# A change to a kernel

A Trainium2 kernel in raw Bass. Each change is traced through the code before it is run; then its result is given, and at the end why.

## The inputs

From the reference program:

~~~python
D_MODEL = 1024
BATCH = 1
SEQ = 128
DEPTH = 1
DEC_BATCH = 1
DEC_SEQ = 512
PAST_LEN = 128
GRID_W = 64
RW_HD = 64
RW_W = D_MODEL // 2
RW_HEADS = RW_W // RW_HD
RW_DECAY_LORA = 64
RW_AAA_LORA = 64
RW_GATE_LORA = 128
RW_DECAY_SCALE = 0.606531
RW_LN_EPS = 64e-5
GLA_HEADS = 4
GLA_V_W = D_MODEL - RW_W
GLA_QK_W = GLA_V_W // 2
GLA_DV = GLA_V_W // GLA_HEADS
GLA_DK = GLA_QK_W // GLA_HEADS
GLA_GK_LORA = 16
GLA_GATE_NORM = 16.0
GLA_CHUNK = 32
N_GROUPS = 4
EXPERTS_PER_GROUP = 4
N_EXPERTS = N_GROUPS * EXPERTS_PER_GROUP
D_EXPERT = 256
TOP_K_IN_GROUP = 2
N_MOD = 6
EPS = 1e-6
IN_SPLITS = (RW_W, RW_W, RW_W, RW_DECAY_LORA, RW_DECAY_LORA, RW_AAA_LORA, RW_AAA_LORA, RW_GATE_LORA,
             GLA_QK_W, GLA_QK_W, GLA_V_W, GLA_V_W, GLA_GK_LORA, GLA_GK_LORA)
D_IN = RW_W * 3 + RW_DECAY_LORA * 2 + RW_AAA_LORA * 2 + RW_GATE_LORA + GLA_QK_W * 2 + GLA_V_W * 2 + GLA_GK_LORA * 2
kernel_name = "bidir_rwkv7_gla_hier_moe_prefix_ctx"
~~~

The reference program's inputs, by name, type and shape:

~~~text
x_prompt: float32 [1, 128, 1024]
x_sample: float32 [1, 512, 1024]
state_rwkv: float32 [1, 1, 2, 8, 64, 64]
state_gla: float32 [1, 1, 2, 4, 64, 128]
c: float32 [1, 1024]
c_ctx: float32 [1024]
norm1_g: float32 [1, 1024]
norm2_g: float32 [1, 1024]
w_ada: float32 [1, 1024, 6144]
b_ada: float32 [1, 6144]
w_in: float32 [1, 1024, 3488]
w_out: float32 [1, 1024, 1024]
rw_conv: float32 [1, 3, 3, 1536]
rw_w0: float32 [1, 2, 512]
rw_w2: float32 [1, 2, 64, 512]
rw_a0: float32 [1, 2, 512]
rw_a2: float32 [1, 2, 64, 512]
rw_g2: float32 [1, 128, 512]
rw_k_k: float32 [1, 512]
rw_k_a: float32 [1, 512]
rw_r_k: float32 [1, 8, 64]
rw_ln_w: float32 [1, 512]
rw_ln_b: float32 [1, 512]
gla_gk2: float32 [1, 2, 16, 256]
gla_gk_b: float32 [1, 2, 256]
gla_norm_g: float32 [1, 128]
moe_w_group: float32 [1, 1024, 4]
moe_b_group: float32 [1, 4]
moe_w_expert: float32 [1, 1024, 16]
moe_b_expert: float32 [1, 16]
moe_w1: float32 [1, 16, 1024, 256]
moe_w3: float32 [1, 16, 1024, 256]
moe_w2: float32 [1, 16, 256, 1024]
final_g: float32 [1024]
~~~

## The kernel

This version passes the check below. Parts that the changes do not touch are left out, as marked.

~~~python
import concourse.bass as bass
from concourse import mybir
from contextlib import ExitStack
def trunk_program(nc, x_prompt, x_sample, state_rwkv, state_gla, c, c_ctx, norm1_g, norm2_g, w_ada, b_ada,
                  w_in, w_out, rw_conv, rw_w0, rw_w2, rw_a0, rw_a2, rw_g2, rw_k_k, rw_k_a, rw_r_k,
                  rw_ln_w, rw_ln_b, gla_gk2, gla_gk_b, gla_norm_g, moe_w_group, moe_b_group,
                  moe_w_expert, moe_b_expert, moe_w1, moe_w3, moe_w2, final_g,
                  y_prompt, y_sample, new_state_rwkv, new_state_gla):
    f32 = mybir.dt.float32
    i32 = mybir.dt.int32
    u32 = mybir.dt.uint32
    ALU = mybir.AluOpType
    ACT = mybir.ActivationFunctionType
    AXX = mybir.AxisListType.X
    P = 128
# ... lines 16 to 18 left out
    LAT = x_sample.shape[1]
    NT = (CTX + LAT) // P
    T = CTX + LAT
    GW = 64
    GH = LAT // GW
# ... lines 24 to 52 left out
    with ctx:
        def sb(name, n, parts=P):
            return ctx.enter_context(nc.sbuf_tensor(name, [parts, n], f32))
        def sem(name):
            return ctx.enter_context(nc.semaphore(name))
        SLAB = KT * 512
        RING = 2
        RAWL = (GH + 2) * (GW + 2)
# ... lines 61 to 149 left out
        for d in range(2):
# ... lines 151 to 159 left out
            g.m, g.em, g.pc = ed[:, 0], [ed[:, 1], ed[:, 2]], [ed[:, 3], ed[:, 4]]
# ... lines 161 to 244 left out
        before = lora_b[:, T + 4 * NT * NE:T + 4 * NT * NE + 2 * EPG * EPG]
# ... lines 246 to 270 left out
        filled = sem("filled")
# ... lines 272 to 279 left out
        def unit(n):
            return [("pl", n), ("pc", n)]
# ... lines 282 to 310 left out
        jobs += unit("v0") + turn(11) + rank_jobs("a", 1) + [("pl", "lg")] + [("kl", i) for i in range(RC)] + [("kc",)]
        jobs += unit("v1") + [("L", 0, 0), ("L", 0, 1)] + unit("v2") + [("L", 1, 0), ("L", 1, 1)] + unit("v3")
        jobs += [("bonus",), ("pc", "lg")]
# ... lines 314 to 318 left out
        fill = {"X64": [("gate", 0)], "G": [("yT", 0, 0), ("yT", 0, 1)]}
        for H in range(-1, NS):
            s, l = H + 1, H + 3
            inside = lambda h, js: js if 0 <= h < NS else []
            last = lambda h, key: fill[key] if h == NS - 1 else []
            jobs += inside(s, pair("k", s)) + inside(H, pair("WU", H))
            jobs += inside(s, [("tK", s)] + pair("b", s) + pair("Z8", s) + [("X8t", s)]) + inside(H, pair("G", H)) + last(H, "G")
            jobs += inside(s, [("tB", s), ("tA", s)] + pair("X16", s) + pair("Z16", s)) + inside(H, [("seq", H, 0)])
            jobs += inside(H if H < NS - 2 else -1, [("seq", H, 1)]) + inside(s, [("X16t", s)]) + inside(H, pair("Y", H))
            if H == 1:
                jobs += [("st", 0), ("st", 1), ("s0",), ("mrow",)]
            jobs += inside(s, pair("X32", s) + [("AV", s), ("X32t", s)] + pair("Z32", s)) + inside(l, pair("L", l)) + inside(s, pair("X64", s)) + last(s, "X64")
        for n in range(NT - 1):
            jobs += [("gate", n + 1), ("out", n, 0), ("out", n, 1), ("yT", n + 1, 0), ("yT", n + 1, 1)]
            if n >= 1:
                jobs += [("xT1", n - 1, 0), ("xT1", n - 1, 1)]
            if n == 1:
                jobs += [("rc",)]
            if n >= 2:
                jobs += [("router", n - 2)]
        jobs += [("xT1", NT - 2, 0), ("xT1", NT - 2, 1), ("router", NT - 3), ("router", NT - 2), ("out", NT - 1, 0)]
        jobs += [("rank", 0), ("xT1", NT - 1, 0), ("out", NT - 1, 1), ("xT1", NT - 1, 1), ("router", NT - 1), ("rank", 1)]
        for r in range(NT):
            jobs += [("ids", r)]
            for e in range(NE):
                i = r * NE + e
                if e == 0:
                    jobs += [("xT", i, 0), ("xT", i, 1)]
                jobs += [("ug", i)]
                if e < NE - 1:
                    jobs += [("xT", i + 1, 0), ("xT", i + 1, 1)]
                if e == 0:
                    jobs += [("sw", r)]
                if e > 0:
                    jobs += [("dn", i - 1, 0), ("dn", i - 1, 1)]
                jobs += [("aT", i)]
            jobs += [("dn", i, 0), ("dn", i, 1)]
            jobs += [("sel", r, t, h) for t in range(NT) for h in range(2)]
        J = {k: i for i, k in enumerate(jobs)}
        assert len(J) == len(jobs)
        def bank(key):
            return PS[J[key] % NB]
        def wait_filled(eng, *key):
            eng.wait_ge(filled, J[key] + 1)
        def wait_result(eng, *key):
            eng.wait_ge(drained[J[key] % NB], J[key] // NB + 1)
        slabs = [(("ada", 0), 0), (("ada", 1), 1), (("ada", 2), 0), (("ada", 3), 1), ("qk", 0), ("vg", 1), (("ada", 4), 0),
                 ("og", 0), (("ada", 5), 1), ("r", 1), (("ada", 6), 0), (("ada", 7), 0), ("lora", 0), ("k", 1), (("ada", 8), 0),
                 (("ada", 9), 0), (("ada", 10), 0), (("ada", 11), 0), ("v", 1)]
        NS1 = len(slabs)
        def slab_before(i):
            same = [j for j in range(i) if slabs[j][1] == slabs[i][1]]
            return same[-1] if same else None
        def slab_count(i):
            return len([j for j in range(i + 1) if slabs[j][1] == slabs[i][1]])
        slab_in = [sem(f"slab_in{i}") for i in range(RING)]
        s_small = sem("small_loads")
        s_x = [sem(f"x_load{t}") for t in range(NT)]
        s_rank = sem("low_rank_weights")
        s_const = sem("constants")
        s_ident = sem("identity_ready")
        s_xn = sem("xn_ready")
        s_cond = sem("cond_ready")
        s_g1 = sem("gain1_ready")
        s_adarow = sem("ada_rows")
        s_conv = sem("conv_done")
        s_kk = sem("kk_squares")
        s_tap = sem("first_taps")
        s_slg = sem("gate_inputs_bounded")
        s_prod = sem("bonus_products")
        s_lora = sem("lora_inputs")
        s_lgx = sem("gla_gates_in")
        s_lgt = sem("gla_gates_mid")
        s_wx = sem("decay_in")
        s_wm = sem("decay_mid")
        s_cl = sem("decay_cumsums")
        s_dve = sem("vector_steps")
        s_act = sem("scalar_steps")
        s_pool = sem("pool_steps")
        block = ctx.enter_context(nc.Block())
        def steps(eng, chain):
            count = {}
            def tell(ins, s):
                count[s.name] = count.get(s.name, 0) + 1
                ins.then_inc(s, 1)
                eng.wait_ge(s, count[s.name])
            def own(ins):
                tell(ins, chain)
            def out_of(ins, *key):
                ins.then_inc(drained[J[key] % NB], 1)
                eng.wait_ge(drained[J[key] % NB], J[key] // NB + 1)
            return own, tell, out_of
        s_turn = sem("array_half_done")
        s_eps = sem("epsilons")
        s_ogx = sem("og_bounded")
        s_xnr = sem("x_normalised")
        s_hT = [sem(f"h_columns{j}") for j in range(2)]
        COLS = [(0, 2, 4), (1, 3, 5, 7, 6)]
        COLS_DONE = [(1, 0), (0, 0), (1, 1), (0, 1), (1, 2), (1, 3), (0, 2), (1, 4)]
        s_bon = sem("bonus_inputs")
        s_gz = sem("gla_zero_states")
        s_g2 = sem("adaln_complete")
        s_zero_src = sem("zero_rows_ready")
        s_zd = sem("zero_rows_stored")
        s_blk = [sem(f"block_rows_stored{d}") for d in range(2)]
        s_L = [sem(f"blocks_in{d}") for d in range(2)]
        s_sub = [sem(f"blocks_inverted{d}") for d in range(2)]
        s_back = [sem(f"inverse_blocks_stored{d}") for d in range(2)]
        s_inv = [sem(f"inverse_in{d}") for d in range(2)]
        MCUR = [0] + [(p - 1) % 2 for p in range(1, NT)]
        lgkT = kk_b[:, 0:T]
        def adarow(n):
            return adarow_b[:, (n % 2) * 512:(n % 2) * 512 + 512]
        rt_v, at_ = {}, 0
        for nme, shp in (("hg", (NT, NG)), ("mg", (NT,)), ("gd", (NT, NG)), ("ge", (NT, NG)), ("beaten", (NT, NR)),
                         ("m", (NT,)), ("m1", (NT,)), ("m2", (NT,)), ("E", (NT,)), ("w1", (NT,)), ("w2", (NT,)), ("o1", (NT, NE)), ("o2", (NT, NE)), ("rk", (2 * NT,)),
                         ("ps", (2 * NT,)), ("in", (2 * NT,)), ("ib", (2 * NT,)), ("mc", (1,))):
            n_ = 1
            for z in shp:
                n_ *= z
            v_ = a2_sb[:, at_:at_ + n_]
            if len(shp) == 2:
                v_ = v_.rearrange("p (t n) -> p t n", t=shp[0])
            if len(shp) == 3:
                v_ = v_.rearrange("p (t n m) -> p t n m", t=shp[0], n=shp[1])
            rt_v[nme] = v_
            at_ += n_
        first_ids = maskD[:, 0:NT * NE].rearrange("p (t n) -> p t n", t=NT)
        second_ids = maskD[:, NT * NE:2 * NT * NE].rearrange("p (t n) -> p t n", t=NT)
        LAST = {("ada", n): ("ada", n) for n in range(2 * NMOD)}
        LAST.update({"qk": ("pc", "g1"), "vg": ("vg", NT - 1), "og": ("og", NT - 1), "r": ("pc", f"r{RC - 1}"),
                     "k": ("pc", f"k{RC - 1}"), "v": ("pc", f"v{RC - 1}"), "lora": ("pc", "la")})
        s_wlg = sem("gate_weights_in")
        s_lgl = sem("latent_gate_inputs")
        s_condt = sem("condition_columns")
        s_lgk = sem("gla_gate_weights")
# ... lines 455 to 481 left out
        s_gout = sem("gla_states_out")
        s_wo = sem("head_norm_and_gate_weights")
        s_wr = sem("routing_weights")
        s_wrg = sem("routing_weights_times_gain")
        s_fg = sem("final_gain_loaded")
        s_mcol = sem("late_condition_columns_ready")
        s_mrow = sem("late_condition_rows_stored")
        s_ga1 = sem("residual_gain_in")
        s_h2g = sem("h2_gain_and_shift_in")
        s_ga2 = sem("expert_gain_in")
        s_wout = sem("w_out_loaded")
        s_rwdone = sem("rwkv_done")
        s_y = sem("head_norm_stats")
        s_yr = sem("head_norm_rstd")
        s_ya = sem("rwkv_rows")
        s_xt = sem("x_again")
        s_x1 = sem("x1_rows")
        s_x1r = sem("x1_rstd")
        s_h2 = sem("h2_rows")
        s_rg = sem("router_in")
        s_rex = sem("router_exps")
        s_sg = sem("gate_exps")
        s_ac = sem("expert_acts")
        s_w13 = [sem(f"w13_in{i}") for i in range(WSLOTS)]
        s_w2 = [sem(f"w2_in{i}") for i in range(WSLOTS)]
        s_h2d = sem("h2_stored")
        s_tri = sem("routing_constants")
        s_pick = sem("picks_ready")
        s_most = sem("largest_count_ready")
        s_oh = sem("slot_onehots")
        s_shw = sem("shift_times_routing_weights")
        s_x1h = sem("last_x1_rows_half_ready")
        s_idx = sem("slot_tokens_ready")
        s_xg = [sem(f"gathered{i}") for i in range(3)]
        s_ys = [sem(f"expert_rows_stored{i}") for i in range(2)]
        s_pw = sem("pick_weights_ready")
        s_gain = sem("slot_gains_half_ready")
        s_own = sem("own_slots_ready")
        s_yrow = sem("expert_rows_ready")
        s_yg = [sem(f"expert_rows_in{t}") for t in range(NT)]
        s_pos = sem("pick_slots_ready")
        s_finr = sem("final_rstd")
        s_yout = sem("y_out")
        s_ydma = sem("y_stored")
        def step(h):
            p, d = divmod(h, 2)
            return p, d, segs[d], PAIRS[p][d]
        def first(p, d):
            return d == 0 if p == 0 else p < NT - p
        def rounds(eng, body):
            n = []
            def count_known():
                eng.wait_ge(s_most, 1)
                n.append(eng.value_load(most[0:1, 0:1], min_val=0, max_val=T))
            def further(r):
                with eng.If(n[0] > r * P):
                    body(r, None)
                    if r + 1 < NT:
                        further(r + 1)
            body(0, count_known)
            further(1)
        def chunk(d, k):
            return k if d == 0 else 1 - k
        def bc(ap, axis, n):
            v = ap.unsqueeze(axis)
# ... lines 547 to 552 stand in the diff
            dst = {"r": rT, "k": kT, "v": vT}[n[0]][:, c_ % RC]
            lat = r[:, 0:RAWL].rearrange("p (y x) -> p y x", x=GW + 2)
            return c_, dst, lat, r[:, RAWL:RAW], dst[:, P:T].rearrange("p (y x) -> p y x", x=GW)
        def tap(c_, i, j):
            q = vcv + (3 * i + j) * 3 * RC + c_
            return vec[:, q:q + 1]
        w_in_v = w_in[0].rearrange("(k p) n -> p k n", p=P)
        w_out_v = w_out[0].rearrange("(k p) n -> p k n", p=P)
        w_ada_v = w_ada[0].rearrange("(k p) n -> p k n", p=P)
        def slab_dmas(sp, i):
            what, s = slabs[i]
            if isinstance(what, tuple):
                n = what[1]
                sp.dma_start(ring[:, s], w_ada_v[:, :, n * 512:(n + 1) * 512]).then_inc(slab_in[s], 16)
                return
            lo, n = {"qk": (oQG, 512), "vg": (oVG, 512), "og": (oOG, 512), "r": (oR, 512),
                     "k": (oK, 512), "v": (oV, 512), "lora": (oLW, 256)}[what]
            sp.dma_start(ring[:, s, :, 0:n], w_in_v[:, :, lo:lo + n]).then_inc(slab_in[s], 16)
        @block.sync
        def _(sp):
            rows1 = [(b_ada[0].rearrange("(r c) -> r c", c=P), NMOD * KT), (norm1_g[0].rearrange("(r c) -> r c", c=P), KT),
                     (norm2_g[0].rearrange("(r c) -> r c", c=P), KT),
                     (rw_w0[0].rearrange("d (r c) -> (d r) c", c=P), 2 * RC), (rw_a0[0].rearrange("d (r c) -> (d r) c", c=P), 2 * RC),
                     (rw_k_k[0].rearrange("(r c) -> r c", c=P), RC), (rw_k_a[0].rearrange("(r c) -> r c", c=P), RC),
                     (rw_r_k[0].rearrange("(r a) c -> r (a c)", a=2), RC), (gla_gk_b[0].rearrange("d (r c) -> (d r) c", c=P), 2 * GC)]
            at = 0
            for src, n in rows1:
                sp.dma_start(region1[at:at + n, 0:P], src).then_inc(s_small, 16)
                at += n
            sp.dma_start(region1[0:NV2, P:2 * P], rw_conv[0].rearrange("i j (r c) -> (i j r) c", c=P)).then_inc(s_small, 16)
            sp.dma_start(region1[0:KT, 2 * P:3 * P], c_ctx.rearrange("(r c) -> r c", c=P)).then_inc(s_small, 16)
            sp.dma_start(region1[KT:2 * KT, 2 * P:3 * P], c[0].rearrange("(r c) -> r c", c=P)).then_inc(s_small, 16)
            for i in range(RING):
                slab_dmas(sp, i)
            for i in range(RING, NS1):
                if i == 2 * RING:
                    sp.dma_start(w_lgk, w_in_v[:, :, oLGK:oLGK + 2 * GKL]).then_inc(s_lgk, 16)
                    sp.wait_ge(s_zero_src, 1)
                    for q in range(4):
                        for d in range(2):
                            sp.dma_start(gk2_sb[(2 * q + d) * GKL:(2 * q + d + 1) * GKL, d], gla_gk2[0, d]).then_inc(s_lgk, 16)
                if i == 3 * RING:
                    sp.dma_start(w2_sb[:, :], rw_w2[0].rearrange("d k n -> (d k) n")).then_inc(s_rank, 16)
                    sp.dma_start(a2_sb[:, :], rw_a2[0].rearrange("d k n -> (d k) n")).then_inc(s_rank, 16)
                    sp.wait_ge(s_zero_src, 1)
                    for n in range(2):
                        sp.dma_start(inv_dram[n].rearrange("(p x) -> p x", p=P), cl_b[:, 0:2 * NH * HS // P]).then_inc(s_zd, 16)
                    sp.dma_start(ys_dram[LE * P:NE * P, :].rearrange("(p a) (b n) -> p (a b) n", a=NE - LE, n=512),
                                 bc(cl_b[:, 0:512], 1, 2 * (NE - LE))).then_inc(s_zd, 16)
                if slabs[i][0] == ("ada", 8):
                    wait_filled(sp, "gkv", NT - 1, 1)
                    sp.dma_start(region2[:, 2 * RAW:2 * RAW + (KT - 1) * P].rearrange("p (k n) -> p k n", k=KT - 1),
                                 w_in_v[:, 0:KT - 1, oLW + 2 * P:oLW + 3 * P]).then_inc(s_wlg, 16)
                    sp.dma_start(w_lg[KT - 1], w_in_v[:, KT - 1, oLW + 2 * P:oLW + 3 * P]).then_inc(s_wlg, 16)
                wait_filled(sp, *LAST[slabs[slab_before(i)][0]])
                slab_dmas(sp, i)
            def inverse_back(h):
                p, d, g, t = step(h)
                mine = slice(64 * d, 64 * d + 64)
                sp.wait_ge(s_sub[d], p + 1)
                if h == 0:
                    sp.wait_ge(s_zd, 48)
                if p >= 1:
                    sp.wait_ge(s_inv[d], 32 * p)
                sp.dma_start(diagonal_blocks(inv_dram[d]), BX[mine, :].rearrange("p (i j) -> p i j", i=16)).then_inc(s_back[d], 16)
# ... lines 618 to 640 left out
            wait_filled(sp, "pc", "lg")
# ... lines 642 to 697 left out
            def load_experts(r, count_known):
                if r >= 1:
                    sp.wait_ge(s_ydma, 16 * r * NT)
                for e in range(NE):
                    i = r * NE + e
                    if i < WSLOTS:
                        continue
# ... lines 705 to 718 left out
        def _(pool):
# ... lines 720 to 737 left out
            for half in (slice(0, HD), slice(HD, P)):
# ... lines 739 to 742 left out
                for d in range(2):
                    for v, w in ((mA[half, d, 0], 32), (mA[half, d, 2], 16), (m8[half], 8)):
                        if d == 1 and w == 8:
                            continue
# ... lines 747 to 859 left out
        def _(act):
            own, tell, out_of = steps(act, s_act)
            def A(out, in_, func=ACT.Copy, **kw):
                return act.activation(out, in_, func, **kw)
            def copy_out(dst, key, src=None, scale=1.0):
                wait_filled(act, *key)
                src = bank(key)[:, :] if src is None else src
                out_of(A(dst, src, scale=scale), *key)
            act.dma_start(x_sb[:, 0], x_prompt[0]).then_inc(s_x[0], 16)
            for t in range(1, NT):
                act.dma_start(x_sb[:, t], x_sample[0, (t - 1) * P:t * P, :]).then_inc(s_x[t], 16)
            act.preload_act_table_set("natural_log_exp_and_others")
            act.wait_ge(s_eps, 1)
            for t in range(NT):
                if t == NT - 2:
                    wait_result(act, "rows")
                    tell(A(stmp, vec[:, vcond:vcond + 2 * KT], ACT.Exp, scale=-1.0), s_cond)
                act.wait_ge(s_x[t], 16)
                own(A(kk_b[:, 0:D], x_sb[:, t], ACT.Square, accum_out=ssum[:, t:t + 1]))
            own(A(rstd, ssum, ACT.Ln, scale=1.0 / D, bias=eps6))
            tell(A(rstd, rstd, ACT.Exp, scale=-0.5), s_xn)
            for k in range(0, KT, 2):
                copy_out(hT[:, k, P:T], ("hl", k))
            copy_out(hT[:, 0:4, 0:P], ("hc", 0), bank(("hc", 0))[:, :].rearrange("p (k t) -> p k t", k=4))
            act.wait_ge(s_g1, 1)
            for k in COLS[0]:
                if k >= 4:
                    wait_result(act, "hc", 1)
                own(A(hT[:, k, P:T], hT[:, k, P:T], ACT.Identity, scale=gscv[:, 0, k, 1:2], bias=modv[:, k, 1:2]))
                tell(A(hT[:, k, 0:P], hT[:, k, 0:P], ACT.Identity, scale=gscv[:, 0, k, 0:1], bias=modv[:, k, 0:1]), s_hT[0])
            def qk_out(n, i):
                sc = HD ** -0.5 if n[0] == "q" else 1.0
                copy_out(qk_g[:, i, P:T], ("pl", n), scale=sc)
                copy_out(qk_g[:, i, 0:P], ("pc", n), bank(("pc", n))[:, 0:P], scale=sc)
            qk_out("q0", 0)
            act.wait_ge(s_lgx, 1)
            act.wait_ge(s_zd, 48)
            own(A(glt, region1[:, KT * T + 2 * GC * T:KT * T + 4 * GC * T], ACT.Abs))
            own(A(glt, glt, ACT.Exp, scale=-1.0))
            tell(A(glt, glt, ACT.Ln, bias=1.0), s_lgt)
            for n, i in (("q1", 1), ("g0", GC), ("g1", GC + 1)):
                qk_out(n, i)
            def gla_exps(p):
                for d in range(2):
                    g = gws[d]
                    act.wait_ge(s_gseg, 2 * p + d + 1)
                    if p >= 1:
                        act.wait_ge(s_gq, 2 * p)
                    own(A(g.e1, g.df, ACT.Exp, scale=1.0 / 16))
                    own(A(g.df, g.df, ACT.Exp, scale=-1.0 / 16))
                    own(A(g.em[p % 2], g.m, ACT.Exp, scale=1.0 / 16))
                    tell(A(g.pc[p % 2], g.m, ACT.Exp, scale=2.0 / 16), s_gexp)
            act.wait_ge(s_gz, 1)
            for d in range(2):
                for h in range(2):
                    act.dma_start(GM[h * HD:(h + 1) * HD, 1, d], state_gla[0, 0, d].rearrange("(c a) k v -> a k c v", a=2)[h]).then_inc(s_gin, 16)
            act.dma_start(gng, gla_norm_g[0].partition_broadcast(P)).then_inc(s_gin, 16)
            for t in range(2):
                copy_out(vg[:, t], ("vg", t))
            gla_exps(0)
            for t in range(2, NT):
                copy_out(vg[:, t], ("vg", t))
            gla_exps(1)
            gla_exps(2)
            act.wait_ge(s_gM, 2)
            for d in range(2):
                for h in range(2):
                    act.dma_start(new_state_gla[0, 0, d].rearrange("(c a) k v -> a k c v", a=2)[h], GM[h * HD:(h + 1) * HD, 0, d]).then_inc(s_gout, 16)
            gla_exps(3)
            def raw_input(n):
                c_, dst, lat, line, out = conv_views(n)
                if c_ >= 2:
                    act.wait_ge(s_conv, c_ - 1)
                if n == "v0":
                    act.wait_ge(s_rawz, 2)
                    act.wait_ge(s_gq, 2 * NT)
                copy_out(lat[:, 1:GH + 1, 1:GW + 1], ("pl", n), bank(("pl", n))[:, :].rearrange("p (y x) -> p y x", x=GW))
# ... lines 937 to 943 stand in the diff
                first_taps(n)
            def projected(dst, n):
                copy_out(dst[:, P:T], ("pl", n))
                copy_out(dst[:, 0:P], ("pc", n), bank(("pc", n))[:, 0:P])
            def ada_rows_out(n):
                wait_filled(act, "adaT", n - 2)
                copy_out(adarow(n), ("ada", n))
            def kk_scaled(i):
                act.wait_ge(s_conv, RC + i + 1)
                tell(A(kkT[:, i], kT[:, i], scale=vec[:, vkk + i:vkk + i + 1]), s_kk)
                tell(A(sq[:, i], kT[:, i], ACT.Square, scale=vec[:, vkk + i:vkk + i + 1]), s_prod)
            def softened(v, scale):
                own(A(v, v, ACT.Exp, scale=scale))
                own(A(v, v, ACT.Ln, bias=1.0))
                tell(A(v, v, ACT.Exp, scale=-1.0), s_lgt)
            def sigmoid(d, j, buf):
                act.wait_ge(s_wx, 2 * d + j + 1)
                v = buf[:, d]
                own(A(v, v, ACT.Exp, scale=-1.0))
                own(A(v, v, ACT.Ln, bias=1.0))
                tell(A(v, v, ACT.Exp, scale=-1.0), s_wm)
            act.wait_ge(s_rawz, 1)
            conv_input("r0")
            gla_exps(4)
            conv_input("r1")
            act.wait_ge(s_ogx, 1)
            tell(A(sgm, yg_b[:, :], ACT.Exp, scale=-1.0), s_sig)
            tell(A(sgm, sgm, ACT.Ln, bias=1.0), s_sig)
            conv_input("r2")
            tell(A(sgm, sgm, ACT.Exp, scale=-1.0), s_sig)
            conv_input("r3")
            heads = lambda v: v.rearrange("p (h k) -> p h k", k=HD)
            def k_factors(h):
                p, d, g, t = step(h)
                if p == 0:
                    act.wait_ge(s_seg, d + 1)
                else:
                    wait_filled(act, "tK", h - 2)
                for i in range(RC):
                    ins = A(g.k[:, i], aa[:, d, i, t * P:(t + 1) * P], ACT.Identity, scale=vec[:, vka + i:vka + i + 1], bias=oneka[:, i:i + 1])
                    own(ins) if i < RC - 1 else tell(ins, s_f)
            def decays(h):
                p, d, g, t = step(h)
                if p == 0:
                    act.wait_ge(s_seg, d + 1)
                else:
                    act.wait_ge(s_rk, h - 1)
                cs = cl[:, d, :, t * P:(t + 1) * P]
                tell(A(g.E1[:, :, 1:HD + 1].rearrange("p (h c) i -> p h c i", c=2), cs.rearrange("p h (c i) -> p h c i", c=2), ACT.Exp, scale=DECAY), s_E1)
            def growths_for_b(h):
                p, d, g, t = step(h)
                if p >= 1:
                    act.wait_ge(s_masked, h - 1)
                    act.wait_ge(s_blk[d], 32 * p)
                tell(A(g.E2b, cl[:, d, :, t * P:(t + 1) * P], ACT.Exp, scale=-DECAY), s_E2b)
            def growths_for_k(h):
                p, d, g, t = step(h)
                if p >= 1:
                    wait_filled(act, "Z32", h - 2, 1)
                tell(A(g.E2k, cl[:, d, :, t * P:(t + 1) * P], ACT.Exp, scale=-DECAY), s_E2k)
            def raw_blocks(h):
                p, d, g, t = step(h)
                for hp in range(2):
                    wait_filled(act, "L", h, hp)
                    out_of(A(g.raw[:, hp::2], heads(bank(("L", h, hp))[:, 0:RC * HD])), "L", h, hp)
            def by_parity(dst, n, h):
                for hp in range(2):
                    copy_out(dst[hp], (n, h, hp), heads(bank((n, h, hp))[:, 0:RC * HD]))
            def halves(v):
                return [v[:, 0::2], v[:, 1::2]]
            def turned(n, h):
                g = step(h)[2]
                copy_out({"tA": g.X[:, :, 0:HD], "tB": g.B[:, 1], "tK": g.ktok}[n], (n, h), heads(bank((n, h))[:, :]))
            def turned_x(n, h):
                copy_out(step(h)[2].XT, (n, h), bank((n, h))[:, :].rearrange("p (h c i) -> p h c i", h=RC, c=2))
            def by_chunk(n, h):
                g = step(h)[2]
                for cp in range(2):
                    copy_out(g.Z[:, cp], (n, h, cp), heads(bank((n, h, cp))[:, 0:RC * HD]))
            def scored_v(h):
                g = step(h)[2]
                copy_out(g.X[:, :, HD:2 * HD], ("AV", h), heads(bank(("AV", h))[:, :]))
            def wu_rows(h):
                g = step(h)[2]
                for j in range(2):
                    copy_out(g.WU[:, 4 * j:4 * j + 4], ("WU", h, j), bank(("WU", h, j))[:, :].rearrange("p (h k) -> p h k", k=2 * HD))
            def first_rows(h):
# ... lines 1031 to 1035 left out
                if h == 1:
# ... lines 1037 to 1042 left out
                    copy_out(mod_rows[0:8 * KT, :], ("mrow",), bank(("mrow",))[0:8 * KT, 0:P])
                    out_of(A(MR[:, 0], bank(("s0",))[:, :].rearrange("p (d h v) -> p d h v", d=2, h=RC)), "s0")
            def head_rstd(n):
                act.wait_ge(s_y, n + 1)
                own(A(rs8, rs8, ACT.Ln, scale=1.0 / HD, bias=epsln))
                tell(A(rs8, rs8, ACT.Exp, scale=-0.5), s_yr)
            def y_columns(n):
                if n >= 1:
                    wait_filled(act, "out", n - 1, 1)
                for j in range(2):
                    copy_out(yT[:, 4 * j:4 * j + 4], ("yT", n, j), bank(("yT", n, j))[:, :].rearrange("p (k t) -> p k t", k=4))
            def x1_rstd(n):
# ... lines 1055 to 1057 left out
                own(A(v, v, ACT.Ln, scale=1.0 / D, bias=eps6))
                tell(A(v, v, ACT.Exp, scale=-0.5), s_x1r)
            def x1_columns(n, halves_=2):
                if n >= 2:
                    wait_filled(act, "router", n - 2)
                for j in range(halves_):
                    copy_out(x1T[:, n % 2, 4 * j:4 * j + 4], ("xT1", n, j), bank(("xT1", n, j))[:, :].rearrange("p (k t) -> p k t", k=4))
# ... lines 1065 to 1067 left out
            own(A(grs20, grs20, ACT.Ln, scale=1.0 / DV, bias=eps6))
            tell(A(grs20, grs20, ACT.Exp, scale=-0.5), s_grs)
# ... lines 1070 to 1093 left out
            tell(A(sq, sq, ACT.Exp, scale=-0.5), s_kkn)
            act.wait_ge(s_lgl, 1)
            out_of(A(slg[:, P:T], bank(("pl", "lg"))[:, :]), "pl", "lg")
            conv_input("v1")
# ... lines 1098 to 1105 left out
            conv_input("v2")
            raw_blocks(1)
            conv_input("v3")
            growths_for_k(0)
            copy_out(slg[:, 0:P], ("pc", "lg"), bank(("pc", "lg"))[:, 0:P])
            for t in range(NT):
                copy_out(vtok[:, t], ("vt", t))
# ... lines 1113 to 1166 left out
            def expert_copies(r, count_known):
# ... lines 1168 to 1172 left out
                for e in range(NE):
                    i = r * NE + e
                    if e == 0:
                        for j in range(2):
                            copy_out(xgT[:, i % 2, 4 * j:4 * j + 4], ("xT", i, j), bank(("xT", i, j))[:, :].rearrange("p (k t) -> p k t", k=4))
# ... lines 1178 to 1180 left out
                    tell(A(sg[:, i % 2], bank(("ug", i))[:, F:2 * F], ACT.Exp, scale=-1.0), s_sg)
                    if e < NE - 1:
                        for j in range(2):
                            copy_out(xgT[:, (i + 1) % 2, 4 * j:4 * j + 4], ("xT", i + 1, j),
                                     bank(("xT", i + 1, j))[:, :].rearrange("p (k t) -> p k t", k=4))
                    copy_out(aT[:, i % 2], ("aT", i), bank(("aT", i))[:, 0:FT * P].rearrange("p (f t) -> p f t", f=FT))
# ... lines 1187 to 1190 left out
                    tell(A(gain_b[e % 2], ga2b[:, 1], scale=slot_w[:, e:e + 1]), s_gain)
# ... lines 1192 to 1195 left out
                for t in range(NT):
# ... lines 1197 to 1200 left out
                    own(A(rstd[:, t:t + 1], rstd[:, t:t + 1], ACT.Ln, scale=1.0 / D, bias=eps6))
                    tell(A(rstd[:, t:t + 1], rstd[:, t:t + 1], ACT.Exp, scale=-0.5), s_finr)
# ... lines 1203 to 1205 left out
        def _(dve):
            own, tell, out_of = steps(dve, s_dve)
            TT, TS, STT = dve.tensor_tensor, dve.tensor_scalar, dve.scalar_tensor_tensor
# ... lines 1209 to 1220 left out
            own(TS(stmp, stmp, 1.0, None, ALU.add))
# ... lines 1222 to 1224 left out
            tell(TT(cond32[:, :, 0:2], stmp.rearrange("p (c k) -> p k c", c=2), condv.rearrange("p c k -> p k c"), ALU.mult), s_condt)
            own(TS(oneka, vec[:, vka:vka + RC], -1.0, 1.0, ALU.mult, ALU.add))
            def ada_rows_out(n):
                wait_filled(dve, "ada", n)
                if n >= 2:
                    wait_filled(dve, "adaT", n - 2)
                out_of(dve.tensor_copy(adarow(n), bank(("ada", n))[:, :]), "ada", n)
            def ada_turned_out(n):
                wait_filled(dve, "adaT", n)
                out_of(TT(modv[:, 4 * n:4 * n + 4, :], bank(("adaT", n))[:, 0:8].rearrange("p (b c) -> p b c", c=2),
                          bc(vec[:, vb_ada + 4 * n:vb_ada + 4 * n + 4], 2, 2), ALU.add), "adaT", n)
            def normalise_x(tiles):
                for t in tiles:
                    ins = TS(x_sb[:, t], x_sb[:, t], rstd[:, t:t + 1], None, ALU.mult)
                    own(ins) if t < NT - 1 else tell(ins, s_xnr)
            def h_lat_out(k):
                wait_filled(dve, "hl", k)
                out_of(dve.tensor_copy(hT[:, k, P:T], bank(("hl", k))[:, :]), "hl", k)
            dve.wait_ge(s_xn, 1)
            normalise_x(range(NT))
            ada_rows_out(0)
            ada_rows_out(1)
            h_lat_out(1)
            h_lat_out(3)
            ada_turned_out(0)
            ada_rows_out(2)
            h_lat_out(5)
            h_lat_out(7)
            wait_filled(dve, "hc", 1)
            out_of(dve.tensor_copy(hT[:, 4:8, 0:P], bank(("hc", 1))[:, :].rearrange("p (k t) -> p k t", k=4)), "hc", 1)
            ada_turned_out(1)
            ada_rows_out(3)
            ada_turned_out(2)
            ada_turned_out(3)
            tell(STT(gscv[:, 0], modv[:, KT:2 * KT, :], 1.0, bc(vec[:, vn1:vn1 + KT], 2, 2), ALU.add, ALU.mult), s_g1)
            for k in COLS[1]:
                if k == 1:
                    wait_result(dve, "hc", 0)
                elif k == 6:
                    wait_result(dve, "hl", 6)
                own(TS(hT[:, k, P:T], hT[:, k, P:T], gscv[:, 0, k, 1:2], modv[:, k, 1:2], ALU.mult, ALU.add))
                tell(TS(hT[:, k, 0:P], hT[:, k, 0:P], gscv[:, 0, k, 0:1], modv[:, k, 0:1], ALU.mult, ALU.add), s_hT[1])
            dve.wait_ge(s_xn, 1)
            for key, sl, n in ((("lgkl",), slice(P, T), LAT), (("lgkc",), slice(0, P), P)):
                wait_filled(dve, *key)
                out_of(dve.tensor_copy(lgkT[:, sl], bank(key)[:, 0:n]), *key)
            for i in range(GC):
                for d in range(2):
                    wait_filled(dve, "gkl", d, i)
                    out_of(TS(gcl[:, d, i, P:T], bank(("gkl", d, i))[:, :], vec[:, vgb + d * GC + i:vgb + d * GC + i + 1], None, ALU.add), "gkl", d, i)
            wait_filled(dve, "gkc")
            for d in range(2):
                for i in range(GC):
                    j = d * GC + i
                    ins = TS(gcl[:, d, i, 0:P], bank(("gkc",))[:, j * P:(j + 1) * P], vec[:, vgb + j:vgb + j + 1], None, ALU.add)
                    if j < 2 * GC - 1:
                        own(ins)
            out_of(ins, "gkc")
            tell(dve.memset(small[:, 2:3], 1.0), s_lgx)
            dve.wait_ge(s_lgt, 1)
            g_all = region1[:, KT * T + 2 * GC * T:KT * T + 4 * GC * T]
            own(STT(g_all, g_all, 0.0, glt, ALU.min, ALU.subtract))
            tell(dve.memset(GM[:, 0], 0.0), s_gz)
            for d in range(2):
                for i in range(GC):
# ... lines 1290 to 1299 stand in the diff
                wait_filled(dve, "og", t)
                out_of(TS(yg[:, t], bank(("og", t))[:, :], -40.0, None, ALU.max), "og", t)
            def centred_exponents(p):
                for d in range(2):
                    g, t = gws[d], PAIRS[p][d]
                    if p >= 1:
                        dve.wait_ge(s_gq, 2 * p)
                    cs = gcl[:, d, :, t * P:(t + 1) * P].rearrange("p c (j i) -> p c j i", j=2)
                    at = CH - 1 if d == 0 else 0
                    own(TS(g.m, cs[:, :, :, at], 0.5, None, ALU.mult))
                    own(TT(g.df.rearrange("p (c j i) -> p c j i", c=GC, j=2), cs, bc(g.m, 3, CH), ALU.subtract))
                    tell(TS(g.df, g.df, -16.0 * CLAMP, 16.0 * CLAMP, ALU.max, ALU.min), s_gseg)
            def gla_scores(p):
                for d in range(2):
                    g = gws[d]
                    b = bank(("g1", p, d))
                    wait_filled(dve, "g1", p, d)
                    own(TT(g.sT, b[:, 0:4 * HD].rearrange("p (h i) -> p h i", h=GH_N), bc(mk[:, d, 1], 1, GH_N), ALU.mult))
                    out_of(dve.tensor_copy(g.ktok, b[:, 4 * HD:8 * HD].rearrange("p (h i) -> p h i", h=GH_N)), "g1", p, d)
            def gla_states(p):
                for d in range(2):
                    g, t = gws[d], PAIRS[p][d]
                    em, pc = g.em[p % 2], g.pc[p % 2]
                    wait_filled(dve, "goA", p, d)
                    if first(p, d):
                        out_of(dve.tensor_copy(goacc[:, t], bank(("goA", p, d))[:, :]), "goA", p, d)
                    else:
                        out_of(TT(goacc[:, t], bank(("goA", p, d))[:, :], goacc[:, t], ALU.add), "goA", p, d)
                    wait_filled(dve, "gkv", p, d)
                    dve.wait_ge(s_gexp, 2 * p + d + 1)
                    out_of(TT(g.kv, bank(("gkv", p, d))[:, :].rearrange("p (c j v) -> p c j v", c=GC, j=2), bc(em, 3, DV), ALU.mult), "gkv", p, d)
                    if p == 1:
                        dve.wait_ge(s_gin, 16 * 5)
                    M0, c0, c1 = GM[:, 0 if p == 0 else 1, d], chunk(d, 0), chunk(d, 1)
                    own(TT(GM[:, 3, d], M0, bc(em[:, :, c0], 2, DV), ALU.mult))
                    own(TT(GM[:, 2, d], M0, bc(pc[:, :, c0], 2, DV), ALU.mult))
                    own(TT(GM[:, 2, d], GM[:, 2, d], g.kv[:, :, c0], ALU.add))
                    own(TT(GM[:, 4, d], GM[:, 2, d], bc(em[:, :, c1], 2, DV), ALU.mult))
                    own(TT(M0, GM[:, 2, d], bc(pc[:, :, c1], 2, DV), ALU.mult))
                    tell(TT(M0, M0, g.kv[:, :, c1], ALU.add), s_gM)
            def gla_rows(p):
                for d in range(2):
                    t = PAIRS[p][d]
                    wait_filled(dve, "goB", p, d)
                    out_of(TT(goacc[:, t], bank(("goB", p, d))[:, :], goacc[:, t], ALU.add), "goB", p, d)
            centred_exponents(0)
            ada_rows_out(4)
            ada_turned_out(4)
            gla_scores(0)
            centred_exponents(1)
            og_bounded(0)
            gla_states(0)
            og_bounded(1)
            ada_rows_out(5)
            gla_scores(1)
            centred_exponents(2)
            gla_rows(0)
            og_bounded(2)
            ada_turned_out(5)
            gla_states(1)
            og_bounded(3)
            gla_scores(2)
            centred_exponents(3)
            gla_rows(1)
            og_bounded(4)
# ... lines 1365 to 1386 left out
            wait_result(dve, "pl", "lw")
            wait_result(dve, "pc", "lw")
            tell(TS(tlw, tlw, 20.0, None, ALU.min), s_lora)
# ... lines 1390 to 1395 left out
            def low_rank(key, d):
                buf, off = (cl, vw0) if key == "w" else (aa, va0)
                for i in range(RC):
                    wait_filled(dve, key + "l", d, i)
                    q = off + d * RC + i
                    out_of(TS(buf[:, d, i, P:T], bank((key + "l", d, i))[:, :], vec[:, q:q + 1], -40.0, ALU.add, ALU.max), key + "l", d, i)
                wait_filled(dve, key + "c", d)
                for i in range(RC):
                    q = off + d * RC + i
                    ins = TS(buf[:, d, i, 0:P], bank((key + "c", d))[:, i * P:(i + 1) * P], vec[:, q:q + 1], -40.0, ALU.add, ALU.max)
# ... lines 1406 to 1488 left out
            def head_stats(n):
# ... lines 1490 to 1492 left out
                own(TS(mu8, mu8, 1.0 / HD, None, ALU.mult))
# ... lines 1494 to 1571 left out
            tell(TS(tlw, tlw, -2.0, 1.0, ALU.mult, ALU.add), s_lora)
# ... lines 1573 to 1595 left out
            conv("v1")
            a_and_b(1)
            bonus_product(RC - 1)
            conv("v2")
            conv("v3")
# ... lines 1601 to 1605 left out
            for H in range(-1, NS):
# ... lines 1607 to 1631 left out
                if H == 2:
                    wait_result(dve, "pl", "lg")
                    wait_result(dve, "pc", "lg")
                    tell(TS(slg, slg, -40.0, None, ALU.max), s_slg)
# ... lines 1636 to 1649 left out
            def choose(span):
# ... lines 1651 to 1662 left out
                own(TS(R["hg"][:, a_:b_], R["beaten"][:, a_:b_, 0:NG], 0.0, None, ALU.is_equal))
# ... lines 1664 to 1718 left out
            def chosen_weights():
# ... lines 1720 to 1737 left out
                own(TS(R["w1"], R["E"], 1.0, None, ALU.add))
# ... lines 1739 to 1753 left out
            def expert_gates(r, count_known):
# ... lines 1755 to 1757 left out
                if r >= 1:
                    own(TS(R["in"], R["rk"], float(-r * P), None, ALU.add))
# ... lines 1760 to 1767 left out
                own(TS(R["in"], R["rk"], float(r * P), None, ALU.is_ge))
                own(TS(R["ib"], R["rk"], float((r + 1) * P), None, ALU.is_lt))
                own(TT(R["in"], R["in"], R["ib"], ALU.mult))
                own(STT(R["ib"], R["ps"], float(-(r + LE) * P), R["in"], ALU.add, ALU.mult))
                own(TS(R["ib"], R["ib"], float(LE * P), None, ALU.add))
# ... lines 1773 to 1776 left out
                for e in range(LE, NE):
                    ins = TS(own_slot[:, e - LE], tokens, slot_id[:, e:e + 1], None, ALU.is_equal)
# ... lines 1779 to 1791 left out
                for e in range(NE):
# ... lines 1793 to 1796 left out
                    own(TS(sg[:, s], sg[:, s], 1.0, None, ALU.add))
# ... lines 1798 to 1824 left out
        def _(pe):
# ... lines 1826 to 1905 left out
            LATENT, CONTEXT = ("pl", slice(P, T)), ("pc", slice(0, P))
# ... lines 1907 to 1944 left out
            def gla_scores(p):
                for d in range(2):
# ... lines 1947 to 1950 left out
                    for hp in range(2):
                        for c_ in range(GC):
                            for cp in range(2):
                                h = 2 * c_ + hp
                                ins = mm(b[half(cp), h * HD:(h + 1) * HD], kk[half(hp), c_, half(cp)], q[half(hp), c_, half(cp)])
                        if hp == 0:
                            turn = half_done(ins)
                            for c_ in range(GC):
                                tr(b[:, 4 * HD + c_ * P:4 * HD + (c_ + 1) * P], kk[:, c_])
                            pe.wait_ge(s_turn, turn)
                    finish(ins)
            def gla_chunks(p):
                for d in range(2):
# ... lines 1964 to 1968 left out
                    for cp in range(2):
# ... lines 1970 to 1972 left out
                        if cp == 0:
                            turn = half_done(ins)
                            open_bank("goA", p, d)
                            for h in range(GH_N):
                                for c_ in range(2):
                                    insA = mm(bA[half(c_), h * DV:(h + 1) * DV], g.sT[half(c_), h], vg[half(c_), t, h * DV:(h + 1) * DV])
# ... lines 1979 to 1982 left out
            def gla_from_state(p):
                bs, turn = [open_early("goB", p, d) for d in range(2)], [0, 0]
                for hp in range(2):
                    for d in range(2):
# ... lines 1987 to 1992 left out
                        for c_ in range(GC):
                            for cp in range(2):
                                h = 2 * c_ + hp
                                m = GM[half(hp), 3 if cp == chunk(d, 0) else 4, d, c_]
                                ins = mm(bs[d][half(cp), h * DV:(h + 1) * DV], q[half(hp), c_, half(cp)], m)
# ... lines 1998 to 2294 left out
            wait_result(pe, "pl", "la")
            wait_result(pe, "pc", "la")
# ... lines 2297 to 2310 left out
            lgl = open_bank("pl", "lg")
# ... lines 2312 to 2320 left out
            project("v1", w, P)
            scores("L", 0)
            project("v2", w, 2 * P)
            scores("L", 1)
            project("v3", w, 3 * P)
# ... lines 2326 to 2530 left out
~~~

## The check

Each version is built for the chip and then run in the instruction-level simulator with its race detector on. The run must end, and the outputs must be finite and agree with the reference within bounds. A version can fail by a data race, a semaphore race, a deadlock, NaN or inf, wrong values, a read of memory that it has not written, or a refusal by the build. The simulator fills memory that was never written with NaN and refuses most reads of bytes that still belong to an earlier tile.

## Change 1, to the kernel above

~~~diff
--- before.py
+++ after.py
@@ -547,6 +547,7 @@
             shape = list(v.shape)
             shape[axis] = n
             return v.broadcast_to(shape)
+        CENTRE_FIRST = ("v1", "v2", "v3")
         def conv_views(n):
             c_ = tail.index(n)
             r = (raw_v if n[0] == "v" else raw)[:, c_ % 2]
@@ -937,7 +938,8 @@
                 copy_out(line[:, 1:P + 1], ("pc", n), bank(("pc", n))[:, 0:P])
             def first_taps(n):
                 c_, dst, lat, line, out = conv_views(n)
-                own(A(out, lat[:, 0:GH, 0:GW], scale=tap(c_, 0, 0)))
+                if n not in CENTRE_FIRST:
+                    own(A(out, lat[:, 0:GH, 0:GW], scale=tap(c_, 0, 0)))
                 tell(A(dst[:, 0:P], line[:, 0:P], scale=tap(c_, 1, 0)), s_tap)
             def conv_input(n):
                 raw_input(n)
@@ -1290,10 +1292,19 @@
                     chunk_sums(gcl[:, d, i], d)
             def conv(n):
                 c_, dst, lat, line, out = conv_views(n)
-                dve.wait_ge(s_tap, c_ + 1)
-                for m in range(1, 9):
+                if n in CENTRE_FIRST:
+                    wait_filled(dve, "pl", n)
+                    own(TS(out, bank(("pl", n))[:, :].rearrange("p (y x) -> p y x", x=GW), tap(c_, 1, 1), None, ALU.mult))
+                    wait_result(dve, "pl", n)
+                else:
+                    dve.wait_ge(s_tap, c_ + 1)
+                for m in range(9):
+                    if m == (4 if n in CENTRE_FIRST else 0):
+                        continue
                     i, j = m // 3, m % 3
                     own(STT(out, lat[:, i:i + GH, j:j + GW], tap(c_, i, j), out, ALU.mult, ALU.add))
+                if n in CENTRE_FIRST:
+                    dve.wait_ge(s_tap, c_ + 1)
                 own(STT(dst[:, 0:P], line[:, 1:P + 1], tap(c_, 1, 1), dst[:, 0:P], ALU.mult, ALU.add))
                 tell(STT(dst[:, 0:P], line[:, 2:P + 2], tap(c_, 1, 2), dst[:, 0:P], ALU.mult, ALU.add), s_conv)
             def og_bounded(t):
~~~

### Trace

1. The hunks in diff order:
- `CENTRE_FIRST = ("v1", "v2", "v3")` adds a Python tuple.
- `first_taps` (ScalarE) drops the tap (0,0) write of `out = dst[:, P:T]` for v1..v3. It keeps the context tap (1,0) into `dst[:, 0:P]` and the `s_tap` increment.
- `conv` (VectorE), for v1..v3, waits on `filled` and writes `out` from PSUM bank ("pl", n) times tap (1,1). It then waits on `drained`, runs eight latent taps from `lat`, waits for `s_tap` and adds the two context taps. For the other names the loop becomes `range(9)` with m = 0 skipped.

2. Taps. For r0..k3 and v0, m runs 1..8 after ScalarE's (0,0), as before. For v1..v3, tap (1,1) is the start, and m = 0,1,2,3,5,6,7,8 adds the others, which makes nine. The centre view of `lat` is `lat[:, 1:GH+1, 1:GW+1]`, exactly what `copy_out(lat[:, 1:GH + 1, 1:GW + 1], ("pl", n), ...)` fills from the bank at scale 1. The bank is fp32, 512 elements viewed as 8 x 64, and `out` has the same 8 x 64 shape. The context line keeps (1,0), (1,1), (1,2). The arithmetic is that of the reference.

3. Operands. `TS(out, bank, tap, None, ALU.mult)` on VectorE has one PSUM input, a [P,1] SBUF scalar and an SBUF output. The Trainium skill's page on PSUM lets VectorE read PSUM and restricts it to one tensor input from there. One is used, so it is legal.

4. First write of `out`. Does VectorE accumulate onto unwritten bytes? `own(TS(out, ...))` writes all of `dst[:, P:T]`, and `own` waits on the chain semaphore before the first STT. ScalarE no longer writes those columns for v1..v3, so no write-write pair remains there. For reuse of `vT` bytes, conv("v0") still waits for `s_tap`, which follows ScalarE's `s_rawz` and `s_gq` waits. VectorE passes it before v1, as conv v0 keeps the old path. This closes it.

5. Reads of `lat`. After the centre write, `wait_result(dve, "pl", n)` waits for `drained[J % NB] >= J // NB + 1`, incremented by the ScalarE copy into `lat`. The borders were zeroed before `s_rawz`, which v0's chain covers. `line` and `dst[:, 0:P]` are read after `s_tap >= c_ + 1`; the `tell` on `s_tap` comes after the pc copy, whose own completion ScalarE waited for. All reads are ordered.

6. Reuse of the raw buffer. `act.wait_ge(s_conv, c_ - 1)` holds the copy for c_ until conv c_-2 has finished, and `s_conv` still comes last in `conv`. v3 therefore reuses v1's slot only after conv v1. This closes as well.

7. Semaphores. Can another increment meet the new `drained` wait? The value J // NB + 1 of one bank's semaphore is first reached by that bank's job J. Job J + NB must wait for it before filling, so its own increment comes later. No new `drained` increment was added anywhere.

8. Refill of the bank by TensorE. Only ScalarE's copy increments `drained` for ("pl", n), so TensorE is not told of VectorE's read. NB is left out; the PSUM has eight banks, so NB = 8 is taken. Counting from ("pl","v1") as 0: pc v1 1, L00 2, L01 3, pl v2 4, pc v2 5, L10 6, L11 7, pl v3 8. So pl v3 refills v1's bank. Is VectorE's read of v1 finished by then? TensorE runs `scores("L", 1)` before `project("v3", ...)`. Step 1's operands come from `a_and_b(1)`, which VectorE issues after `conv("v1")`. The waits inside `scores` are left out, but that data need would order them.

9. v2 is job 4, refilled by job 12. Jobs 9, 10, 11 are pc v3, bonus and pc lg, and job 12 stands in the left-out lines 314 to 318. If it is a turn of `vT` it may need the convolutions, but the waits are not visible. VectorE issues `bonus_product(RC - 1)` before `conv("v2")`, so the bonus job alone does not prove that read done. v2's refill stays unproven either way. v3 is job 8, refilled by job 16, also in the left-out region or just after it.

10. The bank as shared by its two readers. ScalarE runs `wait_filled(act, "pl", n)` and reads bank ("pl", n). VectorE runs `wait_filled(dve, "pl", n)` and reads the same bank, all partitions, same 512 columns. Does anything order the two? VectorE's wait for ScalarE's drain stands after its read, and ScalarE waits for nothing that follows this read. The previous raw-buffer wait, `s_conv >= c_ - 1`, concerns conv c_-2 only. One `filled` value releases both.

11. The Trainium skill's page on PSUM states that two different engines touching the same bank and quadrant at once raise a collision, a ScalarE read with a VectorE read included, and that colliding readers mostly get wrong data. Reads of the same bytes would be harmless in SBUF, but this is PSUM. In the printed unchanged `conv`, VectorE reads only the SBUF copy, after `s_tap`, so this unordered pair is new.

12. Deadlock. VectorE waits for `filled` of pl n and then for ScalarE's drain. ScalarE needs `s_conv >= c_ - 1`, already given before conv n starts. The old `s_tap` wait demanded more of ScalarE than this, so no cycle appears.

13. Weighing. Arithmetic, first writes, raw slots and semaphores close. The ScalarE and VectorE reads of one bank, released by one `filled` value with no edge between them, are the fault met first, at v1. The possible refill of v2's bank ranks second. The forecast is a report of an unordered PSUM bank access. The doubt is whether the detector counts read against read; if it does not, and the refill edges hold, the version gives right values.

Verdict before the run: it fails with a data race (chance of passing: 40 in 100).

### Result

The version failed with a data race.

~~~text
PsumBankConflict: PSUM bank conflict (core 0): Activation READ(bank0) and the earlier DVE READ(bank0) both use PSUM bank 0, partitions 0-31, and nothing orders them: the earlier instruction is DVE instruction #384 and engine Activation is only synchronized with DVE instructions through #369.
Prior Instruction I-5843 : DVE TensorScalarPtr wait:S[filled]>=153 out=[dt.float32@region1_set+6528:[[10256, 128], [1, 512]]] in=[dt.float32@bank0_set:[[512, 128], [1, 512]], dt.float32@vec_set+154:[[220, 128], [1, 1]]] op0=AluOpType.mult reverse0=False op1=AluOpType.bypass reverse1=False apply_transpose=False is_tensor_scalar_addr=False is_scalar_tensor_tensor=False is_tensor_tensor_scan=False negate_second_output=False  update:S[vector_steps]++1
Current Instruction I-2382 : ACT Activation wait:S[filled]>=153 out=[dt.float32@region2_set+67:[[2560, 128], [66, 8], [1, 64]]] in=[dt.float32@bank0_set:[[512, 128], [1, 512]], 0, 1, 0] func=ActivationFunctionType.Copy  update:S[drained0]++1
~~~

## Trying a fix

Step 10 found it: DVE instruction #384 and the Activation copy, both released by `filled` >= 153, read bank 0 unordered. A repair can serialise the readers and put the later one's `drained` increment last, which also settles the refill that steps 8 and 9 left open.

~~~diff
--- before.py
+++ after.py
@@ -935,5 +935,9 @@
                     act.wait_ge(s_rawz, 2)
                     act.wait_ge(s_gq, 2 * NT)
-                copy_out(lat[:, 1:GH + 1, 1:GW + 1], ("pl", n), bank(("pl", n))[:, :].rearrange("p (y x) -> p y x", x=GW))
+                if n in CENTRE_FIRST:
+                    wait_filled(act, "pl", n)
+                    own(A(lat[:, 1:GH + 1, 1:GW + 1], bank(("pl", n))[:, :].rearrange("p (y x) -> p y x", x=GW)))
+                else:
+                    copy_out(lat[:, 1:GH + 1, 1:GW + 1], ("pl", n), bank(("pl", n))[:, :].rearrange("p (y x) -> p y x", x=GW))
                 copy_out(line[:, 1:P + 1], ("pc", n), bank(("pc", n))[:, 0:P])
             def first_taps(n):
@@ -1293,10 +1297,8 @@
             def conv(n):
                 c_, dst, lat, line, out = conv_views(n)
+                dve.wait_ge(s_tap, c_ + 1)
                 if n in CENTRE_FIRST:
                     wait_filled(dve, "pl", n)
-                    own(TS(out, bank(("pl", n))[:, :].rearrange("p (y x) -> p y x", x=GW), tap(c_, 1, 1), None, ALU.mult))
-                    wait_result(dve, "pl", n)
-                else:
-                    dve.wait_ge(s_tap, c_ + 1)
+                    out_of(TS(out, bank(("pl", n))[:, :].rearrange("p (y x) -> p y x", x=GW), tap(c_, 1, 1), None, ALU.mult), "pl", n)
                 for m in range(9):
                     if m == (4 if n in CENTRE_FIRST else 0):
@@ -1304,6 +1306,4 @@
                     i, j = m // 3, m % 3
                     own(STT(out, lat[:, i:i + GH, j:j + GW], tap(c_, i, j), out, ALU.mult, ALU.add))
-                if n in CENTRE_FIRST:
-                    dve.wait_ge(s_tap, c_ + 1)
                 own(STT(dst[:, 0:P], line[:, 1:P + 1], tap(c_, 1, 1), dst[:, 0:P], ALU.mult, ALU.add))
                 tell(STT(dst[:, 0:P], line[:, 2:P + 2], tap(c_, 1, 2), dst[:, 0:P], ALU.mult, ALU.add), s_conv)
~~~

`s_tap` follows the completed ScalarE copy, so VectorE reads the bank second and alone. Its `out_of` gives the single `drained` increment, so a refill waits for both readers. `conv` waits for nothing that the old path did not. The new risk is a deadlock: TensorE now holds each refill until VectorE reaches that `conv`, and some waits stand in left-out lines. The job order makes such a cycle unlikely. Chance of passing: 87 in 100.

The patched version passed the check.

The run confirms that the patched version ends without a race or a deadlock; it was not run on a chip. The patch cures the fault. Waiting for `s_tap` asks slightly more than an order behind the latent copy: it gives up the overlap of the centre product with ScalarE's context copy and tap. VectorE's start from the bank and ScalarE's dropped latent tap stay. The deadlock estimate guessed at left-out waits.

## Why change 1 failed

The Trainium skill's PSUM page gives the rule: two different engines on one bank and quadrant need an order, reads against reads included. Before the change ScalarE was the only reader of what the jobs ("pl", "v1") to ("pl", "v3") leave in their banks, and `conv` read its SBUF copy after `s_tap`. A chip would be harmed too if the reads overlap: the page measured `PSUM_COLLISION` for a ScalarE read with a VectorE read, with wrong data mostly returned.

The trace in hindsight. The forecast was right, and by the true cause. Step 10 decided it with the missing edge, and step 11 gave the rule. Step 13 is false in one point: it put the first fault at v1, but the reported pair is v2's. The scalar operand `vec_set+154` shows it if the 96 rows of `rows1` precede the conv taps: 96 + 4 * 12 + 10 = 154, and 10 is v2's `c_`. The message does not say what kept v1's pair from being reported first. Step 8 took NB = 8 without a printed line; `filled` 153, so job 152, with bank 0 and `drained0` fits it, as 152 is a multiple of 8. Steps 8 and 9 rest on left-out lines. The doubt in step 13 is settled: the detector counts a read against a read. The possible early refill after ScalarE's `drained` was not reported and is not settled for the failing version. The patched version lacks it, since VectorE, the later reader, gives the bank's `drained` increment.

To carry over. When a change adds a second engine's read of a PSUM bank that another engine already drains, look for an order between the two reads, direct or through other waits, wherever they share a quadrant; a shared wait on the producer does not order them against each other, and read against read counts in PSUM. Then see that the bank is freed only after both reads, for example by letting the later reader give the increment.
